# A change to a kernel

A Trainium2 kernel in raw Bass for eight cores. Each change is traced through the code before it is run; then its result is given, and at the end why.

## The inputs

From the reference program:

~~~python
D_MODEL = 1024
BATCH = 8
SEQ = 4096
DEPTH = 1
N_MEM = 256
GRID_W = 64
HEAD_DIM = 128
D_MIX = 2 * D_MODEL
A_WIDTH = D_MIX // 2
A_HEADS = A_WIDTH // HEAD_DIM
A_KV_HEADS = A_HEADS // 4
A_GROUP = A_HEADS // A_KV_HEADS
A_KV_WIDTH = A_KV_HEADS * HEAD_DIM
Q_BLOCK = 128
ROPE_AXIS_DIM = HEAD_DIM // 2
ROPE_THETA = 10000.0
B_WIDTH = D_MIX // 4
B_HEADS = B_WIDTH // HEAD_DIM
B_QKV_WIDTH = 3 * B_WIDTH
N_DIR = 2
CONV_K = 5
CHUNK = 64
M_WIDTH = D_MIX // 4
M_HEADS = M_WIDTH // HEAD_DIM
IN_WIDTHS = (A_WIDTH, A_KV_WIDTH, A_KV_WIDTH, B_QKV_WIDTH, N_DIR * B_HEADS, N_DIR * B_HEADS, M_WIDTH, D_MIX)
IN_WIDTH = A_WIDTH + 2 * A_KV_WIDTH + B_QKV_WIDTH + 2 * N_DIR * B_HEADS + M_WIDTH + D_MIX
EPS = 1e-6
def setup_inputs(seed: int = 0) -> dict:
    key = jax.random.key(seed)
    ks = jax.random.split(key, 16)
    f32 = jnp.float32
    nrm = lambda k, shp: jax.random.normal(k, shp, f32)
    dt = jnp.exp(jax.random.uniform(ks[8], (DEPTH, N_DIR, B_HEADS), f32, np.log(1e-3), np.log(1e-1)))
    return {
        "x": nrm(ks[0], (BATCH, SEQ, D_MODEL)),
        "mem": nrm(ks[1], (BATCH, N_MEM, D_MODEL)),
        "norm_pre_w": 1.0 + 0.02 * nrm(ks[2], (DEPTH, D_MODEL)),
        "w_in": nrm(ks[3], (DEPTH, D_MODEL, IN_WIDTH)) * D_MODEL ** -0.5,
        "q_norm_w": 1.0 + 0.02 * nrm(ks[4], (DEPTH, HEAD_DIM)),
        "k_norm_w": 1.0 + 0.02 * nrm(ks[5], (DEPTH, HEAD_DIM)),
        "conv_w": nrm(ks[6], (DEPTH, CONV_K, B_QKV_WIDTH)) * CONV_K ** -0.5,
        "a_log": jnp.log(jax.random.uniform(ks[7], (DEPTH, N_DIR, B_HEADS), f32, 1.0, 16.0)),
        "dt_bias": dt + jnp.log(-jnp.expm1(-dt)),
        "delta_norm_w": 1.0 + 0.02 * nrm(ks[9], (DEPTH, HEAD_DIM)),
        "mem_norm_w": 1.0 + 0.02 * nrm(ks[10], (DEPTH, D_MODEL)),
        "w_mem_kv": nrm(ks[11], (DEPTH, D_MODEL, 2 * M_WIDTH)) * D_MODEL ** -0.5,
        "w_out": nrm(ks[12], (DEPTH, D_MIX, D_MODEL)) * D_MIX ** -0.5,
        "norm_post_w": 1.0 + 0.02 * nrm(ks[13], (DEPTH, D_MODEL)),
    }
~~~

## The kernel

This version passes the check below. Parts that the changes do not touch are left out, as marked.

~~~python
import contextlib
import itertools
import math
import numpy as np
import concourse.bass as bass
import concourse.mybir as mybir
from concourse.bass_utils import run_bass_kernel_spmd
F32 = mybir.dt.float32
BF16 = mybir.dt.bfloat16
ALU = mybir.AluOpType
AF = mybir.ActivationFunctionType
AX = mybir.AxisListType
# ... lines 13 to 18 left out
def hs(h):
    return slice(h * 128, (h + 1) * 128)
def half(p):
    return slice(64 * p, 64 * p + 64)
def v4(a):
    return a.rearrange("p (h d) -> p h d", h=4)
class Ctx:
    def __init__(self, nc, top, SL):
        self.nc, self.top, self.SL = nc, top, SL
        self.NT, self.NB = SL // 128, SL // 512
        self.pe, self.act, self.dve, self.pool, self.sp = nc.tensor, nc.scalar, nc.vector, nc.gpsimd, nc.sync
        def din(name, shape, dt=F32):
            return nc.dram_tensor(name, shape, dt, kind="ExternalInput").ap()
        def dscr(name, shape, dt=BF16):
            return nc.dram_tensor(name, shape, dt, kind="Internal").ap()
# ... lines 34 to 46 left out
        self.rope_d = din("rope", [128, 2 * SL])
        self.cst_d = din("cst", [128, 7 * 128])
        self.msk_d = din("msk", [128, 5 * 64])
# ... lines 50 to 56 stand in the diff
        self.y_s = dscr("y_s", [SL, 1536])
        self.grow_s = dscr("grow_s", [2, 2, 2, self.NT, 256], F32)
        self.ps = top.enter_context(nc.psum_tensor("ps", [128, 8, 512], F32))
        self.cst = self.tile(top, "cst", [128, 7, 128], F32)
        self.msk = self.tile(top, "msk", [128, 5, 64], F32)
        self.identb = self.tile(top, "identb", [128, 128], BF16)
        self.onesb = self.tile(top, "onesb", [128, 128], BF16)
        self.bones = self.tile(top, "bones", [128, 128], BF16)
        self.cb = self.tile(top, "cb", [128, 4], F32)
        self.gates = self.tile(top, "gates", [128, self.NT, 16], F32)
        self.GC = self.tile(top, "GC", [128, 2, self.NT, 4, 1], F32)
        self.BETA = self.tile(top, "BETA", [128, 2, self.NT, 4, 1], F32)
        self.ETAIL = self.tile(top, "ETAIL", [128, 2, 2, self.NT, 4, 1], F32)
        self.EDC = self.tile(top, "EDC", [128, 2, 2, self.NT, 4, 1], F32)
    def tile(self, st, name, shape, dt):
        return st.enter_context(self.nc.sbuf_tensor("sb_" + name, shape, dt))
    def sem(self, name):
        return self.top.enter_context(self.nc.semaphore(name))
    def psb(self, b):
        return self.ps[:, b, :].bitcast(BF16)
def stage_consts(c):
    dve, sp = c.dve, c.sp
    cst_in, cst_done = c.sem("cst_in"), c.sem("cst_done")
    c.cst_done = cst_done
    sp.dma_start(out=c.cst[:], in_=c.cst_d.rearrange("p (a b) -> p a b", a=7)).then_inc(cst_in, 16)
    sp.dma_start(out=c.msk[:], in_=c.msk_d.rearrange("p (a b) -> p a b", a=5)).then_inc(cst_in, 16)
# ... lines 83 to 87 left out
    dve.tensor_copy(c.identb[:], c.cst[:, 0, :]).then_inc(cst_done, 1)
    dve.tensor_copy(c.onesb[:], c.cst[:, 1, :]).then_inc(cst_done, 1)
    dve.tensor_copy(c.bones[:], c.cst[:, 4, :]).then_inc(cst_done, 1)
    dve.wait_ge(cst_done, 3)
    c.nc.all_engine_barrier()
def stage_front(c, hT, wst, wbf):
    NT, NB, SL = c.NT, c.NB, c.SL
    pe, act, dve, pool, sp = c.pe, c.act, c.dve, c.pool, c.sp
    ps = c.ps
    with contextlib.ExitStack() as st:
        T = lambda name, shape, dt: c.tile(st, name, shape, dt)
        NX = 3
        xt = [T("xt%d" % i, [128, 1024], F32) for i in range(NX)]
# ... lines 101 to 103 left out
        npre = c.npre
        nw = T("nw", [128, 4], F32)
# ... lines 106 to 119 stand in the diff
        f_par, f_wq, f_wv, f_rope = S("f_par"), S("f_wq"), S("f_wv"), [S("f_rope0"), S("f_rope1")]
        f_mm, f_val, f_sum = S("f_mm"), S("f_val"), S("f_sum")
        f_sq, f_ln, f_rs, f_vc = S("f_sq"), S("f_ln"), S("f_rs"), S("f_vc")
        f_ra, f_uv, f_q = S("f_ra"), S("f_uv"), [S("f_q0"), S("f_q1")]
        q_out, v_out = [S("q_out0"), S("q_out1")], [S("v_out0"), S("v_out1")]
        g_mm, g_cp = c.g_mm, c.g_cp
        w_in_v = c.w_in.rearrange("(kc p) n -> p kc n", p=128)
        NU = 5 * NB
# ... lines 128 to 130 left out
        def sp_program():
            def load_x(t):
                if t >= NX:
                    sp.wait_ge(n_hb, t - NX + 1)
                sp.dma_start(out=xt[t % NX][:], in_=c.x[t * 128:(t + 1) * 128, :]).then_inc(x_in[t % NX], 16)
            def load_rope(tb):
                if tb >= 2:
                    sp.wait_ge(f_ra, 4 * 5 * (tb - 1))
                sp.dma_start(out=rope[tb % 2][:], in_=c.rope_d.rearrange("p (a t) -> p a t", a=2)[:, :, tb * 512:(tb + 1) * 512]
                             ).then_inc(f_rope[tb % 2], 16)
            def store_q(u):
                tb, pr = u // 5, u % 5
                for k in range(2):
                    sp.wait_ge(f_q[k], u + 1)
                for h in range(2):
                    dst = c.qT_s[pr // 2][:, (2 * (pr % 2) + h) * SL:(2 * (pr % 2) + h + 1) * SL] if pr < 4 else c.kT_s[h]
# ... lines 147 to 154 stand in the diff
            for t in range(NX, 6):
                load_x(t)
            for u in range(NU):
                tb, pr = u // 5, u % 5
                if pr == 1 and tb + 1 < NB:
                    load_rope(tb + 1)
# ... lines 161 to 165 left out
                if pr >= 1:
                    store_v(4 * tb + pr - 1)
            store_q(NU - 2)
            store_q(NU - 1)
            for i in range(2):
                sp.wait_ge(q_out[i], 32 * (NU // 2))
                sp.wait_ge(v_out[i], 16 * (NT // 2))
        def pool_program():
            pool.dma_start(out=npre[:, :, 0], in_=c.npre_d).then_inc(f_par, 16)
# ... lines 175 to 182 stand in the diff
                    pool.tensor_tensor(wq[:, :, 2 * pr + s, :].rearrange("p k (a m) -> p k a m", m=32), src,
                                       npre[:].unsqueeze(3).to_broadcast([128, 8, 4, 32]), ALU.mult).then_inc(f_wq, 1)
            pool.wait_ge(c.w_in_sem[0], 16)
# ... lines 186 to 191 stand in the diff
            cast(1, 3, 1, 256)
# ... lines 193 to 199 stand in the diff
                pool.dma_start(out=wst[i][:], in_=w_in_v[:, :, 1536 + 512 * i:2048 + 512 * i]).then_inc(c.w_in_sem[i], 16)
            def scale_v(u):
# ... lines 202 to 204 left out
                pool.tensor_tensor(qst[u % 2][:, 1], ra[u % 2][:, 1], rs[u % 2][:], ALU.mult).then_inc(f_q[1], 1)
            for u in range(NU):
                b = u % 2
                pool.wait_ge(f_ra, 4 * (u + 1))
                pool.tensor_tensor(ra[b][:, 0], ra[b][:, 0], ra[b][:, 2], ALU.subtract).then_inc(f_uv, 1)
                pool.tensor_tensor(ra[b][:, 1], ra[b][:, 1], ra[b][:, 3], ALU.add).then_inc(f_uv, 1)
# ... lines 211 to 213 left out
            pool.wait_ge(f_uv, 2 * NU)
            scale_v(NU - 1)
            for i in range(2):
                pool.wait_ge(c.w_in_sem[i], 32 + 16 * (1 - i))
                pool.tensor_tensor(wbf[i][:], wst[i][:], npre[:].to_broadcast([128, 8, 512]), ALU.mult).then_inc(c.w_bf, 1)
        def pe_program():
# ... lines 220 to 232 left out
            def values(t):
                if t == 0:
# ... lines 235 to 243 stand in the diff
                tb, pr = u // 5, u % 5
                if pr == 0:
                    pe.wait_ge(n_ev[0], 2 * (tb + 1))
                    pe.wait_ge(n_ev[1], 2 * (tb + 1))
                pe.wait_ge(f_wq, 2 * (pr + 1))
                for s in range(2):
                    if u >= 2:
                        pe.wait_ge(f_ra, 4 * (u - 2) + 2 * s + 2)
                    for kc in range(8):
                        i = pe.matmul(ps[:, bk(u, s), :], wq[:, kc, 2 * pr + s, :], hT[:, kc, tb * 512:(tb + 1) * 512],
                                      start=(kc == 0), stop=(kc == 7))
                    i.then_inc(f_mm, 1)
                if u >= 1:
# ... lines 257 to 275 stand in the diff
                act.activation(out=junk[:], in_=xt[t % NX][:], func=AF.Square, accum_out=ss[:, t, 0:1]).then_inc(n_ss, 1)
                act.wait_ge(n_ss, 3 * t + 1)
# ... lines 278 to 280 left out
            def evac(t):
                act.wait_ge(n_tr, t + 1)
                act.copy(*hTv(t)).then_inc(n_ev[0], 1)
            def root(u):
                act.wait_ge(f_sum, u + 1)
                if u >= 1:
# ... lines 287 to 296 stand in the diff
                    evac(t - 1)
            for t in range(4, 6):
                stats(t)
            for u in range(NU):
                tb, pr = u // 5, u % 5
# ... lines 302 to 307 left out
                    stats(tile_of(u) + 2)
                if u >= 1:
# ... lines 310 to 325 stand in the diff
                if t >= 2:
                    dve.wait_ge(n_tr, t - 1)
                dve.tensor_scalar(hb[t % 2][:], xt[t % NX][:], ss[:, t, 2:3], None, ALU.mult).then_inc(n_hb, 1)
# ... lines 329 to 331 left out
            def scale_u(u):
                dve.wait_ge(f_rs, u + 1)
                dve.wait_ge(f_uv, 2 * (u + 1))
# ... lines 335 to 347 stand in the diff
                wcol = nw[:, 0:2] if pr < 4 else nw[:, 2:4]
                if pr == 0:
                    dve.wait_ge(f_rope[tb % 2], 16 * (tb // 2 + 1))
# ... lines 351 to 353 left out
                for s in range(2):
                    dve.wait_ge(f_sq, 2 * u + s + 1)
                    for k in range(2):
                        dve.scalar_tensor_tensor(out=ra[b][:, (0, 3)[k] if s == 0 else (2, 1)[k]], in0=ps[:, bk(u, s), :],
                                                 scalar=wcol[:, s:s + 1], in1=rope[tb % 2][:, k if s == 0 else 1 - k],
                                                 op0=ALU.mult, op1=ALU.mult).then_inc(f_ra, 1)
# ... lines 360 to 373 left out
def stage_proj(c, hT, wst, wbf):
    NT, NB, SL = c.NT, c.NB, c.SL
    pe, act, dve, pool, sp = c.pe, c.act, c.dve, c.pool, c.sp
    ps = c.ps
    with contextlib.ExitStack() as st:
        T = lambda name, shape, dt: c.tile(st, name, shape, dt)
# ... lines 380 to 399 left out
        rec, pT, mq, yst = rsd[0], halves(rsd[1]) + halves(rsd[2]), halves(rsd[3]), halves(lnv[0])
        th = sl
        S = c.sem
# ... lines 403 to 406 left out
        npre, w_in_sem, w_bf, g_cp = c.npre, c.w_in_sem, c.w_bf, c.g_cp
# ... lines 408 to 422 left out
        w_in_v = c.w_in.rearrange("(kc p) n -> p kc n", p=128)
# ... lines 424 to 438 left out
        def pool_program():
# ... lines 440 to 459 left out
            for s in range(NBC):
                ct, tb = b_tile(s)
# ... lines 462 to 476 left out
        def sp_program():
            def store_m(b):
                sp.wait_ge(m_y, b + 1)
                sp.dma_start(out=c.mixT_s[b // NB][:, (b % NB) * 512:(b % NB + 1) * 512], in_=yst[b % 2][:]).then_inc(m_out[b % 2], 16)
            for t in range(2):
                sp.dma_start(out=mt[t][:], in_=c.mem[t * 128:(t + 1) * 128, :]).then_inc(m_t, 16)
            for s in range(NBC):
                ct, tb = b_tile(s)
# ... lines 485 to 488 left out
                sp.dma_start(out=c.bT_s[ct, :, tb * 512:(tb + 1) * 512], in_=fst[s % 4][:]).then_inc(f_out[s % 4], 16)
            for s in range(ZS):
                _, _, ct, tb = z_tile(s)
                sp.wait_ge(z_f, s + 1)
                sp.dma_start(out=c.szT_s[ct, :, tb * 512:(tb + 1) * 512], in_=fst[s % 4][:]).then_inc(f_out[s % 4], 16)
# ... lines 494 to 505 left out
        def gate_pe():
            pe.wait_ge(gt_g, 1)
            pe.wait_ge(c.cst_done, 2)
# ... lines 509 to 531 left out
        def gate_act_tail():
# ... lines 533 to 536 left out
            act.wait_ge(gt_cp, 2)
            for p in range(2):
# ... lines 539 to 545 stand in the diff
                    dve.tensor_copy(gab[half(p), :, ph], gv[half(p), :, ph ^ p]).then_inc(gt_ab, 1)
            dve.wait_ge(gt_ab, 4)
            dve.wait_ge(gt_in, 64)
            dve.tensor_tensor(gab[:, 0], gab[:, 0], dtbt[:].to_broadcast([128, 2, NT, 4]), ALU.add).then_inc(gt_ab, 1)
            dve.wait_ge(gt_A, 1)
            dve.tensor_scalar(nA[:], nA[:], -1.0, None, ALU.mult).then_inc(gt_A, 1)
            dve.wait_ge(gt_A, 2)
            dve.wait_ge(gt_u, 2)
            dve.tensor_tensor(Gt, gab[:, 0], nA[:].to_broadcast([128, 2, NT, 4]), ALU.mult).then_inc(gt_g, 1)
# ... lines 555 to 565 left out
        def pe_program():
            for s in range(NBC + 4):
# ... lines 568 to 574 left out
                if s < NBC:
                    ct, tb = b_tile(s)
# ... lines 577 to 586 left out
                if 0 <= v < NBC:
                    ct, tb = b_tile(v)
                    o = tb * 512
                    pe.wait_ge(b_pre, min(v + 2, (ct + 1) * NB))
# ... lines 591 to 620 left out
            for s in range(LZ):
# ... lines 622 to 624 left out
                if s < ZS:
                    g, cl, ct, tb = z_tile(s)
# ... lines 627 to 637 left out
                if b >= 0:
                    h, tb = b // NB, b % NB
# ... lines 640 to 728 left out
        def dve_program():
# ... lines 730 to 735 left out
            for s in range(NBC + 5):
# ... lines 737 to 740 left out
                if s < NBC:
                    ct, tb = b_tile(s)
# ... lines 743 to 751 left out
                if 0 <= m < NBC and b_tile(m)[0] < 8:
# ... lines 753 to 756 left out
                    dve.tensor_tensor(sl[f][:], ps[:, 2 + m % 4, :], rsd[f][:], ALU.mult).then_inc(b_sl, 1)
                e = s - 5
                if e >= 0 and b_tile(e)[0] < 8:
# ... lines 760 to 763 left out
                    dve.tensor_tensor(fst[f][:], sl[f][:], rsd[f][:], ALU.mult).then_inc(b_f, 1)
            gate_dve()
            for s in range(LZ):
                if s == GM + 2:
                    gate_dve_tail()
                if s < ZS:
                    dve.wait_ge(z_th, s + 1)
                    dve.wait_ge(f_out[s % 4], 16 * ((NBC + s) // 4))
                    dve.scalar_tensor_tensor(out=fst[s % 4][:], in0=th[s % 4][:], scalar=1.0, in1=ps[:, s % 3, :],
                                             op0=ALU.add, op1=ALU.mult).then_inc(z_f, 1)
                b = m_block(s, 2)
                if b >= 0:
# ... lines 776 to 780 left out
                    dve.tensor_tensor(yst[b % 2][:], ps[:, 6, :], rec[:], ALU.mult).then_inc(m_y, 1)
# ... lines 782 to 809 left out
def stage_main(c):
    NT, NB, SL = c.NT, c.NB, c.SL
    pe, act, dve, pool, sp = c.pe, c.act, c.dve, c.pool, c.sp
    ps, msk = c.ps, c.msk
    NCH, H = SL // 64, NT
    with contextlib.ExitStack() as st:
# ... lines 816 to 822 stand in the diff
        yq = [T("yq%d" % i, [128, 6, 128], BF16) for i in range(2)]
        BQ = [T("BQ%d" % i, [128, 12, 128], BF16) for i in range(3)]
# ... lines 825 to 843 left out
        ofst = T("ofst", [128, NT, 4, 128], BF16)
        osum = T("osum", [128, 4, 128], F32)
        osq = T("osq", [128, 4, 128], F32)
        sso = T("sso", [128, 3, 4, 1], F32)
        yb = [T("yb%d" % i, [128, 4, 128], BF16) for i in range(2)]
        wos = T("wos", [128, 4, 1024], F32)
        dwt = T("dwt", [128, 1, 1], F32)
        w_load, w_cast = c.sem("w_load"), c.sem("w_cast")
        w_out_v = c.w_out.rearrange("(kc p) n -> p kc n", p=128)
        WS = max(1, SL // 64 // 32)
        S = c.sem
        a_kv, a_q, a_one = [S("a_kv0"), S("a_kv1")], [S("a_q0"), S("a_q1")], S("a_one")
        a_s, a_p, a_o, a_y = (S(n) for n in ("a_s", "a_p", "a_o", "a_y"))
        y_out = [S("y_out0"), S("y_out1")]
        d_bq, d_gr, d_eg = [S("d_bq%d" % i) for i in range(3)], [S("d_gr0"), S("d_gr1")], [S("d_eg0"), S("d_eg1")]
        d_y = [S("d_y0"), S("d_y1")]
# ... lines 860 to 875 left out
        acc = lambda j, a: ps[:, 3 + j, a * 129:a * 129 + 129]
# ... lines 877 to 894 left out
        def delta_sp():
            def load_bq(cc):
# ... lines 897 to 899 left out
                for p in range(2):
                    sp.dma_start(out=BQ[cc % 3][:, :, half(p)], in_=bcts[:, :, lo(cc)[p]]).then_inc(d_bq[cc % 3], 16)
            def load_gr(cc):
# ... lines 903 to 905 left out
                for p in range(2):
                    sp.dma_start(out=GR[cc % 2][half(p)].rearrange("p h i -> p (h i)"),
                                 in_=c.grow_s[0, ph, p, m:m + 1, :].to_broadcast([64, 256])).then_inc(d_gr[cc % 2], 16)
            def load_eg(cc):
# ... lines 910 to 912 left out
                for p in range(2):
                    sp.dma_start(out=EG[cc % 2][:, p].rearrange("d h i -> d (h i)"),
                                 in_=c.grow_s[1, ph, p, m:m + 1, :].to_broadcast([128, 256])).then_inc(d_eg[cc % 2], 16)
# ... lines 916 to 942 left out
        def delta_pe():
            def kt(cc):
# ... lines 945 to 1020 left out
            def z5(cc):
# ... lines 1022 to 1028 left out
                for p in range(2):
                    for h in range(4):
                        pe.matmul(Z[half(p), h], qg[cc % 2][:, h, half(p)], Sb[cc % 2][:, way(cc, p), h], start=(h == 0), stop=False)
# ... lines 1032 to 1038 stand in the diff
            yield
            for s in range(NCH + 2):
# ... lines 1041 to 1069 left out
        def delta_dve():
            def kt(cc):
# ... lines 1072 to 1075 left out
            def kk(cc):
                dve.wait_ge(p_kk, cc + 1)
                dve.wait_ge(g_ea, cc + 1)
                dve.tensor_tensor(slots(W[0][:, :, 0]), byslot(ZQ[:, :, 1]), byslot(EA[cc % 2][:]), ALU.mult).then_inc(v_a0, 1)
                dve.wait_ge(e_i, cc + 1)
                for p in range(2):
                    dve.tensor_tensor(Ibd[cc % 3][half(p), :, half(p)], ZQ[half(p), :, 0], EI[cc % 2][half(p)], ALU.mult).then_inc(v_in, 1)
            def n0(s):
                dve.wait_ge(p_n0, s + 1)
                dve.tensor_copy(W[0][:, :, 2], XY[:, :, 2]).then_inc(v_n0, 1)
                dve.tensor_tensor(NI[0][:], XY[:, :, 2], eye, ALU.add).then_inc(v_n0, 1)
            def level(s, k):
                dve.wait_ge(p_l, 6 * s + k)
                if k <= 4:
                    dve.tensor_tensor(NI[k % 2][:], XY[:, :, 2], eye, ALU.add).then_inc(v_l, 1)
                    dve.tensor_copy(W[k % 2][:], XY[:, :, 0:3]).then_inc(v_l, 1)
                elif k == 5:
                    dve.tensor_tensor(NI[1][:], XY[:, :, 2], eye, ALU.add).then_inc(v_l, 1)
                    dve.tensor_copy(W[1][:, :, 1], XY[:, :, 1]).then_inc(v_l, 1)
                else:
                    for p in range(2):
                        dve.tensor_copy(byslot(Fbd[half(p), :, half(p)]), slots(XY[half(p), :, 1])).then_inc(v_f, 1)
# ... lines 1098 to 1214 left out
        def pool_program():
            def decay(cc):
# ... lines 1217 to 1223 left out
                pool.tensor_tensor(BS[:], msk[:, 2 + 2 * ph:3 + 2 * ph, :].to_broadcast([128, 4, 64]), col(c.BETA, cc, 64), ALU.mult).then_inc(g_bs, 1)
                pool.wait_ge(g_t, 2 * cc + 1)
                pool.tensor_tensor(tE[:], tE[:], msk[:, 1 + 2 * ph:2 + 2 * ph, :].to_broadcast([128, 4, 64]), ALU.add).then_inc(g_t, 1)
            def decay_a(cc):
# ... lines 1228 to 1231 left out
                pool.tensor_tensor(EA[cc % 2][:], EI[cc % 2][:], BS[:], ALU.mult).then_inc(g_ea, 1)
            def scaled(cc):
# ... lines 1234 to 1239 left out
                pool.tensor_tensor(v(kg[b][:]), v(BQ[cc % 3][:, 4:8]), eg, ALU.mult).then_inc(g_kq, 1)
                if cc >= 2:
                    pool.wait_ge(p_z5, cc - 1)
                pool.tensor_tensor(v(qg[b][:]), v(BQ[cc % 3][:, 0:4]), eg, ALU.mult).then_inc(g_kq, 1)
            def tail(cc):
# ... lines 1245 to 1247 left out
                for p in range(2):
                    pool.tensor_tensor(ktl[cc % 2][:, p], KV[cc % 2][:, 0:4], col(c.ETAIL[:, p], cc, 128), ALU.mult).then_inc(g_ktl, 1)
            def square(cc):
# ... lines 1251 to 1253 left out
                pool.tensor_tensor(osq[:], osum[:], osum[:], ALU.mult).then_inc(g_sq, 1)
            def load_wo(k):
                if k >= 1:
                    pool.wait_ge(w_cast, 4 * k)
                pool.dma_start(out=wos[:], in_=w_out_v[:, 4 * k:4 * k + 4, :]).then_inc(w_load, 16)
            def cast_wo(k):
                if k % 4 == 0:
                    pool.wait_ge(w_load, 16 * (k // 4 + 1 + 1))
                if 8 <= k < 12:
                    pool.tensor_tensor(c.wo[:, k, :], wos[:, k % 4, :], dwt[:, 0].to_broadcast([128, 1024]), ALU.mult).then_inc(w_cast, 1)
                else:
                    pool.tensor_copy(c.wo[:, k, :], wos[:, k % 4, :]).then_inc(w_cast, 1)
# ... lines 1266 to 1272 left out
            for s in range(NCH + 2):
                if s - 2 >= H:
                    square(s - 2)
                if s % WS == WS - 1 and s // WS < 16:
                    cast_wo(s // WS)
                    if s // WS % 4 == 3 and s // WS < 15:
                        load_wo(s // WS // 4 + 1)
                if s + 2 < NCH:
                    decay(s + 2)
                if s < NCH:
                    scaled(s)
                    if s >= 1:
                        for p in range(2):
                            d = way(s, p)
                            pool.wait_ge(v_st, 2 * (s - 1) + way(s - 1, d) + 1)
                            pool.tensor_tensor(Sp[:, d], St[:, d], edc(s, p), ALU.mult).then_inc(g_sp, 1)
                if s + 2 < NCH:
                    decay_a(s + 2)
# ... lines 1291 to 1302 stand in the diff
                    sp.wait_ge(a_s, (b - 1) * HB)
                sp.dma_start(out=qt[b % 2][:, 0:w * 256], in_=c.qT_s[g][:, i0 * 128:(i0 + 2 * w) * 128]).then_inc(a_q[b % 2], 16)
            def store_q(b):
                sp.wait_ge(a_y, 4 * (b + 1))
                for head, t, n, k in stores[b]:
                    sp.dma_start(out=c.y_s[t * 128:(t + n) * 128, hs(head)].rearrange("(a t) d -> t a d", t=128),
                                 in_=yq[b % 2][:, k:k + n, :]).then_inc(y_out[b % 2], 16)
# ... lines 1310 to 1315 stand in the diff
                    store_q(b - 1)
                for k in range(phases(hh)):
                    next(delta, None)
            store_q(NBLK - 1)
            for _ in delta:
# ... lines 1321 to 1325 left out
        phases = lambda hh: counts[hh] - (counts[hh - 1] if hh > 0 else 0)
        pieces = lambda hh: upto[hh] - (upto[hh - 1] if hh > 0 else 0)
        def pe_program():
            def scores(hh):
# ... lines 1330 to 1342 stand in the diff
            for hh in range(NH):
                b, (kt, j) = hh // HB, order[hh % HB]
                g, _, w = blocks[b]
                pe.wait_ge(a_p, hh + 1)
                if hh + 3 < NH:
# ... lines 1348 to 1355 stand in the diff
                    next(delta, None)
            for _ in delta:
                pass
        def act_program():
            delta = delta_act()
            for hh in range(NH):
                act.wait_ge(a_s, hh + 1)
                w = blocks[hh // HB][2] * 128
                act.activation(out=pT[hh % NP][:, 0:w], in_=ps[:, hh % 3, 0:w], func=AF.Exp, scale=SCALE).then_inc(a_p, 1)
                if hh >= 2:
                    for k in range(phases(hh - 2)):
                        next(delta, None)
# ... lines 1368 to 1380 stand in the diff
                if b >= 2 and j == 0:
                    dve.wait_ge(y_out[b % 2], stored(b - 2))
                v = ps[:, 3 + j, 0:w * 129].rearrange("p (a e) -> p a e", a=w)
                t = slice(j * w, (j + 1) * w)
# ... lines 1385 to 1387 left out
                dve.tensor_tensor(yq[b % 2][:, t], v[:, :, 0:128], rec[b % 2][:, t].to_broadcast([128, w, 128]), ALU.mult).then_inc(a_y, 1)
# ... lines 1389 to 1401 left out
def stage_out(c):
    NT, NB, SL = c.NT, c.NB, c.SL
    pe, act, dve, pool, sp = c.pe, c.act, c.dve, c.pool, c.sp
    ps = c.ps
    with contextlib.ExitStack() as st:
        T = lambda name, shape, dt: c.tile(st, name, shape, dt)
        wo = c.wo
        npost = T("npost", [128, 1024], F32)
        ym = [T("ym%d" % i, [128, 12, 128], BF16) for i in range(3)]
        mm_t = [T("mm%d" % i, [128, 4, 512], BF16) for i in range(2)]
        sz = [T("sz%d" % i, [128, 16, 512], BF16) for i in range(2)]
        mx = [T("mx%d" % i, [128, 12, 128], BF16) for i in range(2)]
        xt = [T("xt6%d" % i, [128, 1024], F32) for i in range(2)]
        yt = [T("yt%d" % i, [128, 1024], F32) for i in range(2)]
        junk = T("junk6", [128, 1024], BF16)
        ss = T("st6", [128, NT, 4], F32)
        S = c.sem
        o_par = S("o_par")
        o_yin, o_m, o_x = [S("o_yin%d" % i) for i in range(3)], [S("o_m0"), S("o_m1")], [S("o_x0"), S("o_x1")]
        o_tr, o_mx, o_mz, o_mm, o_rms, o_y, o_r = (S(n) for n in ("o_tr", "o_mx", "o_mz", "o_mm", "o_rms", "o_y", "o_r"))
        o_st = [S("o_st0"), S("o_st1")]
        mixv = c.mixT_s.rearrange("c p t -> p c t")
        szv = c.szT_s.rearrange("c p t -> p c t")
        pin = lambda t: ps[:, (t % 2) * 2:(t % 2) * 2 + 2, :].rearrange("p a b -> p (a b)")
        ptr = lambda t, k: c.psb(4 + 2 * (t % 2) + k)
        def sp_program():
            def load_block(qb):
                if qb >= 2:
                    sp.wait_ge(o_mm, 4 * (qb - 1))
                    sp.wait_ge(o_mx, 8 * (qb - 1))
                sp.dma_start(out=sz[qb % 2][:], in_=szv[:, :, qb * 512:(qb + 1) * 512]).then_inc(o_m[qb % 2], 16)
                sp.dma_start(out=mm_t[qb % 2][:], in_=mixv[:, :, qb * 512:(qb + 1) * 512]).then_inc(o_m[qb % 2], 16)
            def load_y(t):
                if t >= 3:
                    sp.wait_ge(o_tr, t - 2)
                sp.dma_start(out=ym[t % 3][:].rearrange("p h d -> p (h d)"), in_=c.y_s[t * 128:(t + 1) * 128, :]).then_inc(o_yin[t % 3], 16)
            load_y(0)
            load_block(0)
            load_y(1)
            load_block(1)
            for t in range(NT):
                if t + 2 < NT:
                    load_y(t + 2)
                if t >= 2:
                    sp.wait_ge(o_r, t - 1)
                sp.dma_start(out=xt[t % 2][:], in_=c.x[t * 128:(t + 1) * 128, :]).then_inc(o_x[t % 2], 16)
                if t % 4 == 3 and t // 4 + 2 < NB:
                    load_block(t // 4 + 2)
        def pool_program():
            pool.dma_start(out=npost[:], in_=c.npost_d).then_inc(o_par, 16)
            for t in range(NT):
                pool.wait_ge(o_y, t + 1)
                pool.wait_ge(o_x[t % 2], 16 * (t // 2 + 1))
                pool.tensor_tensor(yt[t % 2][:], yt[t % 2][:], xt[t % 2][:], ALU.add).then_inc(o_r, 1)
                pool.wait_ge(o_r, t + 1)
                pool.dma_start(out=c.out[t * 128:(t + 1) * 128, :], in_=yt[t % 2][:]).then_inc(o_st[t % 2], 16)
            for i in range(2):
                pool.wait_ge(o_st[i], 16 * (NT // 2))
        def pe_program():
            def turn(t):
                pe.wait_ge(o_yin[t % 3], 16 * (t // 3 + 1))
                if t >= 2:
                    pe.wait_ge(o_mx, 2 * (t - 1))
                for a in range(12):
                    i = pe.transpose(ptr(t, a // 8)[:, hs(a % 8)], ym[t % 3][:, a, :], c.identb[:])
                i.then_inc(o_tr, 1)
            turn(0)
            for t in range(NT):
                qb, sub = t // 4, t % 4
                if t + 1 < NT:
# ... lines 1472 to 1475 left out
                if t >= 2:
                    pe.wait_ge(o_y, t - 1)
# ... lines 1478 to 1491 left out
        def dve_program():
            def gate(t):
                qb, sub = t // 4, t % 4
                if sub == 0:
                    dve.wait_ge(o_m[qb % 2], 32 * (qb // 2 + 1))
                    dve.tensor_tensor(mm_t[qb % 2][:], mm_t[qb % 2][:], sz[qb % 2][:, 12:16, :], ALU.mult).then_inc(o_mz, 1)
                dve.wait_ge(o_tr, t + 1)
                if t >= 2:
                    dve.wait_ge(o_mm, t - 1)
                for k, (a0, a1) in enumerate(((0, 8), (8, 12))):
                    dve.tensor_tensor(mx[t % 2][:, a0:a1, :], ptr(t, k)[:, 0:(a1 - a0) * 128].rearrange("p (a i) -> p a i", a=a1 - a0),
                                      sz[qb % 2][:, a0:a1, hs(sub)], ALU.mult).then_inc(o_mx, 1)
            gate(0)
            dve.wait_ge(o_par, 16)
            for t in range(NT):
                if t + 1 < NT:
                    gate(t + 1)
                dve.wait_ge(o_rms, 3 * t + 3)
                if t >= 2:
                    dve.wait_ge(o_st[t % 2], 16 * (t // 2))
                dve.scalar_tensor_tensor(out=yt[t % 2][:], in0=pin(t), scalar=ss[:, t, 2:3], in1=npost[:],
                                         op0=ALU.mult, op1=ALU.mult).then_inc(o_y, 1)
        sp_program()
        pool_program()
        pe_program()
        act_program()
        dve_program()
        c.nc.all_engine_barrier()
def build_nc(SL=4096):
    nc = bass.Bass("TRN2", target_bir_lowering=False)
    with contextlib.ExitStack() as top:
        c = Ctx(nc, top, SL)
        stage_consts(c)
        with contextlib.ExitStack() as p12:
            hT = c.tile(p12, "hT", [128, 8, SL], BF16)
            c.npre = c.tile(p12, "npre", [128, 8, 1], F32)
            c.w_in_sem = [c.sem("w_in0"), c.sem("w_in1")]
            c.w_bf, c.g_mm, c.g_cp = c.sem("w_bf"), c.sem("g_mm"), c.sem("g_cp")
            wst = [c.tile(p12, "wst%d" % i, [128, 8, 512], F32) for i in range(2)]
            wbf = [c.tile(p12, "wbf%d" % i, [128, 8, 512], BF16) for i in range(2)]
            stage_front(c, hT, wst, wbf)
            stage_proj(c, hT, wst, wbf)
        c.wo = c.tile(top, "wo", [128, 16, 1024], BF16)
        stage_main(c)
        stage_out(c)
    return nc
def host_consts(SL):
    t = np.arange(SL)
    inv = 10000.0 ** (-np.arange(0, 64, 2, dtype=np.float32) / 64.0)
# ... lines 1541 to 1544 left out
    rope = np.concatenate([np.tile(v.reshape(SL, 64).T, (2, 1)) for v in (cos, sin)], 1)
# ... lines 1546 to 1598 left out
def kernel(**inputs):
    SL = inputs["x"].shape[1]
# ... lines 1601 to 1605 left out
~~~

## The check

Each version is built for the chip and then run in the instruction-level simulator with its race detector on. The run must end, and the outputs must be finite and agree with the reference within bounds. A version can fail by a data race, a semaphore race, a deadlock, NaN or inf, wrong values, a read of memory that it has not written, or a refusal by the build. The simulator fills memory that was never written with NaN and refuses most reads of bytes that still belong to an earlier tile. The race detector takes semaphore waits and drains, with what follows from them, as order. Queue order serves between TensorE's matmuls and transposes, except in the row-tile case below; on another engine it does not order a compute instruction's write after an earlier compute instruction's read, whatever the distance. It also counts as data races, when nothing orders them, two engines on one PSUM bank and 32-partition quadrant, reads included; two matmuls from different row tiles of one tiling mode into one bank and quadrant; and two Pool instructions in which different Q7 cores both read or both write the same 16 partitions, the cores being counted from each operand's start partition. A wait on an engine's compute instruction covers its earlier compute instructions. Most reads of SBUF or PSUM bytes last written under another tensor's name are refused, padding included.

## Change 1, to the kernel above

~~~diff
--- before.py
+++ after.py
@@ -50,7 +50,7 @@
         self.out = nc.dram_tensor("out", [SL, 1024], F32, kind="ExternalOutput").ap()
         self.qT_s = dscr("qT_s", [2, 128, 4 * SL])
         self.kT_s = dscr("kT_s", [2, 128, SL])
-        self.v_s = dscr("v_s", [SL, 256])
+        self.v_s = dscr("v_s", [2, 128, self.NT, 130])
         self.bT_s = dscr("bT_s", [12, 128, SL])
         self.szT_s = dscr("szT_s", [16, 128, SL])
         self.mixT_s = dscr("mixT_s", [4, 128, SL])
@@ -106,14 +106,14 @@
         wq = T("wq", [128, 8, 10, 128], BF16)
         wv = T("wv", [128, 8, 256], BF16)
         wg = T("wg", [128, 8, 16], BF16)
-        wgf = T("wgf", [128, 8, 16], F32)
         rope = [T("rope%d" % i, [128, 2, 512], F32) for i in range(2)]
         sq = [T("sq%d" % i, [128, 2, 512], BF16) for i in range(2)]
         rs = [T("rs%d" % i, [128, 512], F32) for i in range(2)]
+        wgf = rs[1][:, 0:128].rearrange("p (k n) -> p k n", k=8)
         ln = T("ln", [128, 512], F32)
         ra = [T("ra%d" % i, [128, 4, 512], F32) for i in range(2)]
         qst = [T("qst%d" % i, [128, 2, 512], BF16) for i in range(2)]
-        vst = [T("vst%d" % i, [128, 256], BF16) for i in range(2)]
+        vst = [T("vst%d" % i, [128, 2, 130], BF16) for i in range(2)]
         S = c.sem
         x_in = [S("x_in%d" % i) for i in range(NX)]
         n_ss, n_hb, n_tr, n_ev = S("n_ss"), S("n_hb"), S("n_tr"), [S("n_ev0"), S("n_ev1")]
@@ -147,8 +147,10 @@
                     sp.dma_start(out=dst[:, tb * 512:(tb + 1) * 512].rearrange("(s d) t -> d s t", s=2),
                                  in_=qst[u % 2][half(h)]).then_inc(q_out[u % 2], 16)
             def store_v(t):
+                if t == 0:
+                    sp.wait_ge(c.cst_done, 5)
                 sp.wait_ge(f_vc, t + 1)
-                sp.dma_start(out=c.v_s[t * 128:(t + 1) * 128, :], in_=vst[t % 2][:]).then_inc(v_out[t % 2], 16)
+                sp.dma_start(out=c.v_s[:, :, t, :].rearrange("g p e -> p g e"), in_=vst[t % 2][:]).then_inc(v_out[t % 2], 16)
             for t in range(NX):
                 load_x(t)
             load_rope(0)
@@ -175,8 +177,7 @@
             pool.dma_start(out=nw[:], in_=c.qkw_d).then_inc(f_par, 16)
             pool.dma_start(out=wst[0][:], in_=w_in_v[:, :, 0:512]).then_inc(c.w_in_sem[0], 16)
             pool.dma_start(out=wst[1][:], in_=w_in_v[:, :, 512:1024]).then_inc(c.w_in_sem[1], 16)
-            pool.dma_start(out=wgf[:], in_=w_in_v[:, :, 3072:3088]).then_inc(f_par, 16)
-            pool.wait_ge(f_par, 48)
+            pool.wait_ge(f_par, 32)
             def cast(k, pr, b, c0):
                 for s in range(2):
                     src = wst[b][:, :, c0:c0 + 256].rearrange("p k (a s m) -> p k a s m", s=2, m=32)[:, :, :, s, :]
@@ -186,6 +187,7 @@
             cast(0, 0, 0, 0)
             cast(0, 1, 0, 256)
             pool.wait_ge(f_wq, 4)
+            pool.dma_start(out=wgf, in_=w_in_v[:, :, 3072:3088]).then_inc(f_par, 16)
             pool.dma_start(out=wst[0][:], in_=w_in_v[:, :, 1024:1536]).then_inc(c.w_in_sem[0], 16)
             pool.wait_ge(c.w_in_sem[1], 16)
             cast(1, 2, 1, 0)
@@ -193,7 +195,8 @@
             pool.wait_ge(c.w_in_sem[0], 32)
             cast(2, 4, 0, 0)
             pool.tensor_tensor(wv[:], wst[0][:, :, 256:512], npre[:].to_broadcast([128, 8, 256]), ALU.mult).then_inc(f_wv, 1)
-            pool.tensor_tensor(wg[:], wgf[:], npre[:].to_broadcast([128, 8, 16]), ALU.mult).then_inc(f_wv, 1)
+            pool.wait_ge(f_par, 48)
+            pool.tensor_tensor(wg[:], wgf, npre[:].to_broadcast([128, 8, 16]), ALU.mult).then_inc(f_wv, 1)
             pool.wait_ge(f_wq, 10)
             pool.wait_ge(f_wv, 1)
             for i in range(2):
@@ -235,9 +238,20 @@
                     pe.wait_ge(f_wv, 1)
                 else:
                     pe.wait_ge(f_vc, t)
+                    pe.wait_ge(g_cp, t // 4)
                 for kc in range(8):
                     i = pe.matmul(ps[:, 7, 0:256], hT[:, kc, t * 128:(t + 1) * 128], wv[:, kc, :], start=(kc == 0), stop=(kc == 7))
                 i.then_inc(f_val, 1)
+            def gate(tb):
+                pe.wait_ge(f_wv, 2)
+                pe.wait_ge(f_vc, 4 * (tb + 1))
+                q = 2 * tb // NB
+                for k in range(8):
+                    ck = 8 * tb + k
+                    o = 256 + 16 * (k if q == 0 else 7 - k)
+                    for kc in range(8):
+                        i = pe.matmul(ps[half(q), 7, o:o + 16], hT[:, kc, ck * 64:ck * 64 + 64], wg[:, kc, :], start=(kc == 0), stop=(kc == 7))
+                i.then_inc(g_mm, 1)
             for t in range(4):
                 turn(t)
             for u in range(NU):
@@ -257,19 +271,12 @@
                     sums(u - 1)
                 if tile_of(u) < NT:
                     turn(tile_of(u))
+                if pr == 0 and tb >= 1:
+                    gate(tb - 1)
                 if pr >= 1:
                     values(4 * tb + pr - 1)
             sums(NU - 1)
-            pe.wait_ge(f_wv, 2)
-            for t in range(NT):
-                if t >= 4:
-                    pe.wait_ge(g_cp, t - 3)
-                else:
-                    pe.wait_ge(f_ra, 4 * NU)
-                for q, tk in enumerate((slice(t * 64, t * 64 + 64), slice(SL - 64 - t * 64, SL - t * 64))):
-                    for kc in range(8):
-                        i = pe.matmul(ps[half(q), t % 4, 0:16], hT[:, kc, tk], wg[:, kc, :], start=(kc == 0), stop=(kc == 7))
-                i.then_inc(g_mm, 1)
+            gate(NB - 1)
         def act_program():
             def stats(t):
                 act.wait_ge(x_in[t % NX], 16 * (t // NX + 1))
@@ -287,10 +294,17 @@
                     act.wait_ge(f_rs, u)
                 act.activation(out=ln[:], in_=ps[:, 4 + u % 2, :], func=AF.Ln, scale=1.0 / 128, bias=c.cb[:, 0:1]).then_inc(f_ln, 1)
                 act.wait_ge(f_ln, u + 1)
+                if u == 1:
+                    act.wait_ge(f_wv, 2)
                 if u >= 2:
                     act.wait_ge(f_q[0], u - 1)
                     act.wait_ge(f_q[1], u - 1)
                 act.activation(out=rs[u % 2][:], in_=ln[:], func=AF.Exp, scale=-0.5).then_inc(f_rs, 1)
+            def gate(tb):
+                q = 2 * tb // NB
+                t0 = 8 * tb if q == 0 else SL // 64 - 8 - 8 * tb
+                act.wait_ge(g_mm, tb + 1)
+                act.copy(c.gates[half(q), t0:t0 + 8, :], ps[half(q), 7, 256:384].rearrange("p (t n) -> p t n", t=8)).then_inc(g_cp, 1)
             for t in range(4):
                 stats(t)
                 if t >= 1 and (t - 1) % 2 == 0:
@@ -310,16 +324,16 @@
                     root(u - 1)
                 if tile_of(u) < NT and tile_of(u) % 2 == 0:
                     evac(tile_of(u))
+                if pr == 0 and tb >= 1:
+                    gate(tb - 1)
                 if pr >= 1:
                     t = 4 * tb + pr - 1
                     act.wait_ge(f_val, t + 1)
                     if t >= 2:
                         act.wait_ge(v_out[t % 2], 16 * (t // 2))
-                    act.copy(vst[t % 2][:], ps[:, 7, 0:256]).then_inc(f_vc, 1)
+                    act.copy(vst[t % 2][:, :, 0:128], ps[:, 7, 0:256].rearrange("p (g d) -> p g d", g=2)).then_inc(f_vc, 1)
             root(NU - 1)
-            for t in range(NT):
-                act.wait_ge(g_mm, t + 1)
-                act.copy(c.gates[:, t, :], ps[:, t % 4, 0:16]).then_inc(g_cp, 1)
+            gate(NB - 1)
         def dve_program():
             def normal(t):
                 dve.wait_ge(n_ss, 3 * t + 3)
@@ -335,13 +349,15 @@
                 if u >= 2:
                     dve.wait_ge(q_out[u % 2], 32 * (u // 2))
                 dve.tensor_tensor(qst[u % 2][:, 0], ra[u % 2][:, 0], rs[u % 2][:], ALU.mult).then_inc(f_q[0], 1)
+            for i in range(2):
+                dve.memset(vst[i][:, :, 128:130], 1.0).then_inc(c.cst_done, 1)
             for t in range(4):
                 normal(t)
                 if t >= 1 and (t - 1) % 2 == 1:
                     evac(t - 1)
             evac(3)
             normal(4)
-            dve.wait_ge(f_par, 48)
+            dve.wait_ge(f_par, 32)
             for u in range(NU):
                 tb, pr = u // 5, u % 5
                 b = u % 2
@@ -539,7 +555,7 @@
                 act.activation(out=c.ETAIL[half(p), p, :, :, :, 0], in_=tmpg[half(p)], func=AF.Exp).then_inc(gt_ev, 1)
         def gate_dve():
             dve.memset(c.ETAIL[:], 0.0)
-            dve.wait_ge(g_cp, NT)
+            dve.wait_ge(g_cp, NB)
             gv = c.gates[:].rearrange("p m (k d h) -> p k d m h", k=2, d=2)
             for p in range(2):
                 for ph in range(2):
@@ -816,7 +832,7 @@
         T = lambda name, shape, dt: c.tile(st, name, shape, dt)
         NP = 6
         kT = T("kT", [128, 2, SL], BF16)
-        vp = T("vp", [128, NT, 2, 130], BF16)
+        vp = T("vp", [128, 2, NT, 130], BF16)
         qt = [T("qt%d" % i, [128, 768], BF16) for i in range(2)]
         pT = [T("pT%d" % i, [128, 384], BF16) for i in range(NP)]
         rec = [T("rec%d" % i, [128, 6, 1], F32) for i in range(2)]
@@ -1032,7 +1048,7 @@
                 for h in range(4):
                     i = pe.matmul(Z[:, h], Ibd[cc % 3][:, h], vn[:, h], start=False, stop=(h == 3))
                 i.then_inc(p_z5, 1)
-            pe.wait_ge(a_one, 2)
+            pe.wait_ge(a_one, 1)
             kt(0)
             yield
             kk(0)
@@ -1291,12 +1307,13 @@
                 if s + 1 < NCH:
                     tail(s + 1)
         def sp_program():
-            for g in range(2):
-                sp.dma_start(out=kT[:, g], in_=c.kT_s[g]).then_inc(a_kv[g], 16)
-                if g == 0:
-                    sp.dma_start(out=qt[0][:], in_=c.qT_s[0][:, 0:768]).then_inc(a_q[0], 16)
-                sp.dma_start(out=vp[:, :, g, 0:128], in_=c.v_s[:, hs(g)].rearrange("(t p) d -> p t d", p=128)).then_inc(a_kv[g], 16)
+            def load_vp(g):
+                sp.dma_start(out=vp[:, g], in_=c.v_s[g]).then_inc(a_kv[g], 16)
+            sp.dma_start(out=qt[0][:], in_=c.qT_s[0][:, 0:768]).then_inc(a_q[0], 16)
+            sp.dma_start(out=kT[:, 0], in_=c.kT_s[0]).then_inc(a_q[0], 16)
             delta = delta_sp()
+            next(delta)
+            load_vp(0)
             def load_q(b):
                 g, i0, w = blocks[b]
                 if b >= 2:
@@ -1310,6 +1327,9 @@
             load_q(1)
             for hh in range(NH):
                 b, r = hh // HB, hh % HB
+                if hh == 8:
+                    sp.dma_start(out=kT[:, 1], in_=c.kT_s[1]).then_inc(a_kv[1], 16)
+                    load_vp(1)
                 if r == 2 and 1 <= b < NBLK - 1:
                     load_q(b + 1)
                 if r == 6 and b >= 1:
@@ -1330,13 +1350,11 @@
                 b, (n, j) = hh // HB, order[hh % HB]
                 g, _, w = blocks[b]
                 if hh % HB == 0:
-                    pe.wait_ge(a_q[b % 2], 16 * (b // 2 + 1))
+                    pe.wait_ge(a_q[b % 2], 16 * (b // 2 + 2 - b % 2))
                 if hh == NH // 2:
                     pe.wait_ge(a_kv[1], 32)
                 pe.matmul(ps[:, hh % 3, 0:w * 128], kT[:, g, n * 128:(n + 1) * 128], qt[b % 2][:, j * w * 128:(j + 1) * w * 128],
                           start=True, stop=True).then_inc(a_s, 1)
-            pe.wait_ge(a_kv[0], 32)
-            pe.wait_ge(a_one, 1)
             delta = delta_pe()
             for hh in range(3):
                 scores(hh)
@@ -1348,8 +1366,10 @@
                     scores(hh + 3)
                 if kt == 0 and b > 0:
                     pe.wait_ge(a_y, 4 * (b - 1) + 2 * j + 2)
+                if hh == 0:
+                    pe.wait_ge(a_kv[0], 16)
                 for a in range(w):
-                    i = pe.matmul(acc(j, a), pT[hh % NP][:, hs(a)], vp[:, kt, g, 0:129], start=(kt == 0 and a == 0),
+                    i = pe.matmul(acc(j, a), pT[hh % NP][:, hs(a)], vp[:, g, kt, 0:129], start=(kt == 0 and a == 0),
                                   stop=(kt == NT - 1 and a == w - 1))
                 i.then_inc(a_o, 1)
                 for k in range(pieces(hh)):
@@ -1368,13 +1388,12 @@
             for _ in delta:
                 pass
         def dve_program():
-            dve.memset(vp[:, :, :, 128:130], 1.0).then_inc(a_one, 1)
             dve.memset(Sp[:], 0.0)
             dve.memset(Sb[0][:], 0.0)
             for i in range(3):
                 dve.memset(Ibd[i][:], 0.0)
             dve.memset(Fbd[:], 0.0).then_inc(a_one, 1)
-            dve.wait_ge(a_one, 2)
+            dve.wait_ge(a_one, 1)
             delta = delta_dve()
             def normalise(b, j):
                 w = blocks[b][2]
~~~

### Trace

1. Hunks in order.
- `v_s` becomes `[2, 128, NT, 130]`.
- `wgf` becomes a view of `rs[1][:, 0:128]`, and `vst` becomes `[128, 2, 130]`.
- `store_v` waits `cst_done` 5 at t=0 and writes the new layout.
- The `wgf` DMA moves behind `f_wq` 4, and the `f_par` waits split into 32 and 48.
- PE gate matmuls move from banks 0..3 into bank 7, columns 256:384, one `g_mm` per 512-token block. `values` waits `g_cp`.
- ACT gets `gate(tb)` and a `f_wv` 2 wait in `root(1)`. The value copy is reshaped.
- DVE memsets the `vst` tails and waits `f_par` 32. `gate_dve` waits `g_cp` NB.
- `vp` becomes `[128, 2, NT, 130]`, and `a_one` has one increment.
- SP order in `stage_main` changes: kT[0] counts on `a_q[0]`, one `next(delta)` runs early, and the group 1 loads go at hh=8.
- PE waits and the `vp` index follow; the `vp` memset goes.

2. The v layout. SP writes `c.v_s[:, :, t, :].rearrange("g p e -> p g e")`, shape [128, 2, 130], from `vst` of the same shape. Token t*128+p of head g lands at v_s[g, p, t]. `load_vp` copies v_s[g], [128, NT, 130], into `vp[:, g]`, and PE reads `vp[:, g, kt, 0:129]`. Token and head agree. Every element of 130 is stored for t=0..31, so the load reads no unwritten DRAM. SP's closing `v_out` waits of 16*(NT//2) remain.

3. Who writes vst[:, :, 128:130]? `dve.memset(vst[i][:, :, 128:130], 1.0)` runs twice, taking `cst_done` from 3 to 5. `stage_consts` made three increments and a barrier follows. SP's `wait_ge(c.cst_done, 5)` at t=0 precedes all stores, t=1 included. ACT then writes only 0:128. `gate_pe` waits only 2, already true. Column 128 is therefore 1.0 in every row, which replaces the deleted memset on `vp`.

4. `wgf` over `rs[1]`. The view is 8*16 = 128 fp32 columns, written by a Pool DMA as the first writer of those bytes under the name rs1. Pool waits `f_par` 48, reads it in the `wg` multiply, and makes the second `f_wv` increment. Can ACT overwrite it first? `root(0)` writes rs[0]; `root(1)` has `act.wait_ge(f_wv, 2)` before writing rs[1]. Pool reaches that multiply on weight DMAs and its own casts, before its u loop, so ACT's wait needs nothing from u>=1.
The third `f_par` increment is issued only after Pool has seen 32, so DVE's `wait_ge(f_par, 32)` can be met only by the npre and nw loads. The `nw` data is covered.

5. Gate indices with NB=8, NT=32. The old code put chunk t in half 0, slot t, and chunk 63-t in half 1, slot t.
- tb=0: q=0, chunks 0..7, offsets 256+16k, t0=0. Equal.
- tb=3: chunks 24..31, t0=24. Equal.
- tb=4: q=1, chunk 32+k sits at slot 7-k, t0 = 64-8-32 = 24, so t = 31-k = 63-(32+k). Equal.
- tb=7: t0=0, chunk 56+k goes to t=7-k. Equal.
The largest end column is 256+112+16 = 384, inside the bank. The ACT view 256:384 as (t n) with t=8 has n=16, matching `gates`.

6. Bank 7 now carries values in 0:256 and gates in 256:384. Does the start flag hurt? The Trainium skill's PSUM page says a first matmul clears written-bits over the whole bank and its quadrants, not data. Each group of 8 kc steps finishes before the next starts, on one in-order PE stream, so no open partial sum loses its bits. Earlier finished gate columns keep their data.
Collisions by bank and quadrant: at u=5, `gate(0)` waits `f_vc` 4, so ACT has read values 0..3. At u=6, `values(4)` waits `f_vc` 4 and `g_cp` 1, so ACT's gate read is done. Middle, u=20: `gate(3)` waits `f_vc` 16; `values(16)` waits `g_cp` 4. Last: `gate(7)` waits `f_vc` 32. ACT's own wait is `g_mm` tb+1, on the last matmul of the block, and matmuls complete in program order.

7. Is there a cycle? At u=5tb PE does main matmuls, `sums(u-1)`, a turn, then the gate; ACT does `root(u-1)`, an evac, then the gate. The `f_vc` 4tb needed by PE comes from ACT's u-1 trip, fed by PE's u-1 `values`. ACT's gate comes after the `root` and `evac` that PE's next work needs. `wg` is ready by `f_wv` 2. No cycle among printed lines. `g_cp` totals 8 = NB, matching `gate_dve`.

8. Removed waits: `f_ra` 4*NU guarded banks 0..3 for the old gate matmuls. Those writes are gone. The next writers of those banks are in `stage_proj`; the end of `stage_front` lies in lines left out, so its barrier is not seen. The stage tiles are released and reused there under other names, a reuse that already needed an end-of-stage order. No fault can be read from printed lines.

9. `a_q` counts. Slot 0 gets 16 for qt[0] and 16 for kT[0]. The PE waits 16*(b//2+2-b%2): b=0 gives 32, b=1 gives 16, b=2 gives 48, b=3 gives 32. The supplies are 32, 16, 48, 32. `load_q(2)` first waits `a_s` HB, which follows PE's 32, so its increments cannot stand in for kT.

10. `a_kv[0]` now gets one increment of 16, waited at hh=0 before the first product with `vp`; later trips follow in PE order. `a_kv[1]` gets 32 from the two loads at hh=8, waited in `scores(NH // 2)`, and the group 1 `vp` reads come after it. SP's gates before hh=8 are only `load_q(1)`, `load_q(2)` in block 1 or later, and delta pieces.

11. The early `next(delta)`. SP runs one delta piece before `load_vp(0)`. If that piece waited on PE's delta work, PE would stand at `a_kv[0]` before any piece and both would hang. The printed helpers load BQ, GR and EG; the body's first yield is in lines left out. First loads into fresh slots need no wait, as `load_x` and `load_rope` show in style only. Later pieces run one earlier, and the final `for _ in delta` absorbs the count. This stays an open risk.

12. `a_one`: Fbd's memset makes the sole increment after the Sp, Sb and Ibd memsets on DVE. PE's delta and DVE both wait 1. The printed Pool write to Sp follows `v_st`, a DVE product. No printed wait for 2 is left.

13. Operands: Pool touches only SBUF, ACT reads PSUM and writes SBUF with matching shapes, and DMAs touch no PSUM. Space drops by 512 bytes for wgf and grows 16 for vst; vp is unchanged.

14. Weighing: no printed line yields a fault. The riskiest access is the gate matmul into bank 7 beside ACT's value reads, closed by `pe.wait_ge(f_vc, 4 * (tb + 1))`. What remains is the unseen first piece of `delta_sp` and any unseen wait on `a_one` or `g_cp`. The forecast is a pass.

Verdict before the run: it passes the check (chance of passing: 83 in 100).

### Result

The version passed the check. It also gave the right result on a Trainium2 chip.

## Why change 1 passed

A near version failed with a data race:

~~~text
PsumBankConflict: PSUM bank conflict (core 0): PE WRITE(ps) and the earlier Activation READ(ps) both use PSUM bank 7, partitions 0-31, and nothing orders them: the earlier instruction is Activation instruction #65 and engine PE is only synchronized with Activation instructions through #64.
Prior Instruction I-2925 : ACT TensorCopy out=[dt.float32@sb_gates_set:[[512, 64], [1, 128]]] in=[dt.float32@ps_set+3840:[[4096, 64], [1, 128]]]  update:S[g_cp]++1
[cut]
~~~

From that version to this one (the hunks that bear on the fault; 11 others are left out):

~~~diff
--- before.py
+++ after.py
@@ -241,5 +239,5 @@
                 else:
                     pe.wait_ge(f_vc, t)
-                    pe.wait_ge(g_cp, (t - 1) // 4)
+                    pe.wait_ge(g_cp, t // 4)
                 for kc in range(8):
                     i = pe.matmul(ps[:, 7, 0:256], hT[:, kc, t * 128:(t + 1) * 128], wv[:, kc, :], start=(kc == 0), stop=(kc == 7))
~~~

Bank 7 now holds values in columns 0:256 and gates in 256:384. PE therefore writes a bank that ACT reads for two purposes, and disjoint columns give no protection. The PSUM page and the detector both count any two engines on one bank and 32-partition quadrant.

The tight place is the first value matmul after each gate block. At u=5 `gate(0)` makes `g_mm` 1 and ACT copies columns 256:384, raising `g_cp` to 1. At u=6 PE runs `values(4)`. Its `pe.wait_ge(f_vc, t)` asks for 4, which is reached by ACT's copy of value tile 3, before the gate copy. Only `pe.wait_ge(g_cp, t // 4)`, asking for 1, covers the gate read.

The near version asked for `(t - 1) // 4`, which is 0 at t=4 and reaches 1 only at t=5. Its message names an ACT read at `ps+3840`, which is 7*512+256, the gate columns, with `update:S[g_cp]++1`. PE was synchronized only through ACT #64, one short of #65. The PE instruction is cut from the message; it is likely the first matmul of `values(4)`. The other direction is held by `pe.wait_ge(f_vc, 4 * (tb + 1))` in `gate`.

The trace in hindsight. Step 6 decided it, with the right values: `f_vc` 4 before `gate(0)`, `g_cp` 1 before `values(4)`.

One false step, 10: "SP's gates before hh=8 are only `load_q(1)`, `load_q(2)` in block 1 or later". `load_q(2)` needs b=1 and r=2, so hh=HB+2. As kt runs over all 32 tiles, HB is at least 32, and that call comes after hh=8. The conclusion stands.

Steps 8 and 11 rested on left-out lines: the end of `stage_front` and the first piece of `delta_sp`. The pass settles both for the simulator. The right chip result shows that this version ran correctly there.

To carry over. When a second user moves into other columns of a PSUM bank, take the first write after each read by another engine and compute the wait's value at that exact index; an off-by-one such as `(t - 1) // 4` leaves just that write unordered.
